# A change to a kernel

A Trainium2 kernel in Tile. Each change is traced through the code before it is run; then its result is given, and at the end why.

## The inputs

From the reference program:

~~~python
D_MODEL = 1024
BATCH = 1
SEQ = 2048
DEPTH = 1
DEC_BATCH = 8
DEC_SEQ = 4
PAST_LEN = 16384
PAGE_SIZE = 128
D_MIX = D_MODEL
GLA_HEADS = 4
GLA_DV = (D_MIX // 2) // GLA_HEADS
GLA_DK = GLA_DV // 2
GLA_KW = GLA_HEADS * GLA_DK
GLA_VW = GLA_HEADS * GLA_DV
GLA_GATE_RANK = 16
GLA_GATE_TAU = 16.0
SSD_INNER = D_MIX - GLA_VW
SSD_HEAD_DIM = 64
SSD_HEADS = SSD_INNER // SSD_HEAD_DIM
SSD_GROUPS = 2
SSD_STATE = 128
SSD_CONV = 4
SSD_CONV_CH = SSD_INNER + 2 * SSD_GROUPS * SSD_STATE
CHUNK = 64
MEM_LEN = 256
XA_HEADS = 4
XA_HEAD_DIM = D_MODEL // XA_HEADS
D_FF = -(-8 * D_MODEL // (3 * 256)) * 256
IN_SIZES = (GLA_KW, GLA_KW, GLA_VW, GLA_VW, GLA_GATE_RANK, SSD_INNER, SSD_CONV_CH, SSD_HEADS)
IN_COLS = sum(IN_SIZES)
EPS = 1e-6
kernel_name = 'hymba_gla_ssd_xmem_step'
~~~

The reference program's inputs, by name, type and shape:

~~~text
x_prompt: float32 [1, 2048, 1024]
x_sample: float32 [8, 4, 1024]
mem_prompt: float32 [1, 256, 1024]
state_gla: float32 [1, 8, 4, 64, 128]
state_ssm: float32 [1, 8, 8, 64, 128]
state_conv: float32 [1, 8, 3, 1024]
cache_mem_k: float32 [1, 8, 256, 4, 256]
cache_mem_v: float32 [1, 8, 256, 4, 256]
ln_mix_pre: float32 [1, 1024]
ln_mix_post: float32 [1, 1024]
w_in: float32 [1, 1024, 3096]
gla_gate_w2: float32 [1, 16, 256]
gla_gate_b: float32 [1, 256]
gla_norm_w: float32 [1, 128]
ssd_conv_w: float32 [1, 4, 1024]
ssd_conv_b: float32 [1, 1024]
ssd_dt_bias: float32 [1, 8]
ssd_A_log: float32 [1, 8]
ssd_D: float32 [1, 8]
ssd_norm_w: float32 [1, 512]
w_out: float32 [1, 1024, 1024]
ln_xa_pre: float32 [1, 1024]
ln_xa_post: float32 [1, 1024]
mem_norm_w: float32 [1, 1024]
w_xq: float32 [1, 1024, 1024]
w_xk: float32 [1, 1024, 1024]
w_xv: float32 [1, 1024, 1024]
w_xo: float32 [1, 1024, 1024]
ln_ffn_pre: float32 [1, 1024]
ln_ffn_post: float32 [1, 1024]
w_gate: float32 [1, 1024, 2816]
w_up: float32 [1, 1024, 2816]
w_down: float32 [1, 2816, 1024]
~~~

## The kernel

This version passes the check below. Parts that the changes do not touch are left out, as marked.

~~~python
from contextlib import ExitStack
import numpy as np
import concourse.bass as bass
import concourse.tile as tile
from concourse import mybir
from concourse._compat import with_exitstack
from concourse.masks import make_identity
F32 = mybir.dt.float32
F32R = mybir.dt.float32r
I32 = mybir.dt.int32
AF = mybir.ActivationFunctionType
ALU = mybir.AluOpType
PSUM = bass.MemoryType.PSUM
P = 128
D = 1024
KT = D // P
BT = 512
CH = 128
NS = 32
NR = 8
FF = 2816
FT = FF // P
EPS = 1e-6
MEM = 256
def f(ap):
    return ap.bitcast(F32)
@with_exitstack
def hymba_kernel(ctx: ExitStack, tc: tile.TileContext, a: dict, o: dict, dbg: dict | None = None):
# ... lines 29 to 31 left out
    NB = seq // BT
    NCH = BT // CH
    const = ctx.enter_context(tc.tile_pool(name="const", bufs=1))
    sctx = ctx.enter_context(ExitStack())
    samp = sctx.enter_context(tc.tile_pool(name="samp", bufs=1, side="right"))
    wp = ctx.enter_context(tc.tile_pool(name="wp", bufs=2))
    small = ctx.enter_context(tc.tile_pool(name="small", bufs=4))
    acc = ctx.enter_context(tc.tile_pool(name="acc", bufs=4, space=PSUM))
    mx = ctx.enter_context(tc.tile_pool(name="mx", bufs=4, space=PSUM))
    def mxt():
        return mx.tile([P, 512], F32, name="mx")
    def acct():
        return acc.tile([P, 512], F32, name="acc")
    mixT = tc.dram_tile([P, 8, seq], F32, name="mixT")
    def cload(name, shape, src, eng=None):
        t = const.tile(shape, F32, name=name)
        (eng or nc.scalar).dma_start(out=t, in_=src)
        return t
    ident = const.tile([P, P], F32, name="ident")
    make_identity(nc, ident)
    ones = const.tile([P, P], F32, name="ones")
    nc.vector.memset(ones, 1.0)
    onesr = const.tile([P, P], F32R, name="onesr")
    nc.vector.memset(f(onesr), 1.0)
    epst = const.tile([P, 1], F32, name="epst")
    nc.vector.memset(epst, EPS)
    nhalf = const.tile([P, 8], F32, name="nhalf")
# ... lines 59 to 63 left out
    def wload(src):
        raw = wp.tile([P, 1024], F32, name="wraw", bufs=3)
        nc.sync.dma_start(out=raw, in_=src)
        hi = wp.tile([P, 1024], F32R, name="whi")
        nc.scalar.activation(hi, raw, AF.Copy)
        lo = wp.tile([P, 1024], F32R, name="wlo")
        nc.vector.tensor_tensor(lo, raw, f(hi), op=ALU.subtract)
        return raw, hi, lo
    def three(ps, wh, wl, ah, al, start, stop):
        nc.tensor.matmul(ps, lhsT=wh, rhs=ah, start=start, stop=False)
        nc.tensor.matmul(ps, lhsT=wh, rhs=al, start=False, stop=False)
        nc.tensor.matmul(ps, lhsT=wl, rhs=ah, start=False, stop=stop)
    def rstd_of(ss, n, width, rows=P, cols=1):
        ms = small.tile([P, 8], F32, name="ms")
        nc.vector.tensor_scalar(ms[:rows, :cols], ss, 1.0 / width, EPS, op0=ALU.mult, op1=ALU.add)
        rs = small.tile([P, 8], F32, name=n)
        nc.gpsimd.tensor_tensor(out=rs[:rows, :cols], in0=ms[:rows, :cols], in1=nhalf[:rows, :cols], op=ALU.pow)
        return rs
    s_xbc = samp.tile([P, 8, NR, 7], F32, name="s_xbc")
    s_z = samp.tile([P, 4, NS], F32, name="s_z")
    s_g = samp.tile([P, 4, NS], F32, name="s_g")
    s_q = samp.tile([P, 2, NS], F32, name="s_q")
    s_k = samp.tile([P, 2, NS], F32, name="s_k")
    s_sp = samp.tile([40, NS], F32, name="s_sp")
    s_v = samp.tile([NS, 512], F32, name="s_v")
    nc.scalar.dma_start(out=s_xbc[:, :, :, 0:3], in_=a["state_conv"])
    gate_b = cload("gate_b", [P, 2], a["gla_gate_b"])
    w2 = cload("w2", [16, 256], a["gla_gate_w2"])
    glaw = cload("glaw", [P, 1], a["gla_norm_w"])
# ... lines 93 to 97 left out
    ssdw = cload("ssdw", [P, 4], a["ssd_norm_w"])
    ahead = const.tile([P, 8], F32, name="ahead")
    nc.scalar.activation(ahead, alog, AF.Exp)
    nc.vector.tensor_scalar(ahead, ahead, -1.0, None, op0=ALU.mult)
    triu = const.tile([P, P], F32, name="triu")
    nc.gpsimd.affine_select(out=triu, in_=ones, pattern=[[1, P]], compare_op=ALU.is_ge, fill=0.0, base=0, channel_multiplier=-1)
    maski = const.tile([P, P], I32, name="maski")
    nc.vector.tensor_copy(maski, triu)
    def fold(dst, ps):
        nc.vector.tensor_copy(dst, ps[0:32])
        for g in range(1, 4):
            nc.vector.tensor_tensor(dst, ps[32 * g:32 * g + 32], dst, op=ALU.add)
    def softplus(out, ps, pl, rows, n):
        w = 8 * n
        x = pl.tile([P, 32], F32, name="spx")[:rows, :w]
        nc.vector.tensor_tensor(x.rearrange("p (c h) -> p c h", h=8), ps.rearrange("p (c h) -> p c h", h=8),
                                dtb[:rows].unsqueeze(1).broadcast_to([rows, n, 8]), op=ALU.add)
        e = pl.tile([P, 32], F32, name="spe")[:rows, :w]
        nc.scalar.activation(e, x, AF.Abs)
        nc.scalar.activation(e, e, AF.Exp, scale=-1.0)
        s = pl.tile([P, 32], F32, name="sps")[:rows, :w]
# ... lines 119 to 122 left out
        p = pl.tile([P, 32], F32, name="spp")[:rows, :w]
        nc.vector.tensor_scalar(p, e, 2.0 / 17, 2.0 / 15, op0=ALU.mult, op1=ALU.add)
        for n_ in (13, 11, 9, 7, 5, 3, 1):
            nc.vector.tensor_tensor(p, p, e, op=ALU.mult)
            nc.vector.tensor_scalar(p, p, 2.0 / n_, None, op0=ALU.add)
        nc.vector.tensor_tensor(p, p, s, op=ALU.mult)
        nc.vector.scalar_tensor_tensor(out, x, 0.0, p, op0=ALU.max, op1=ALU.add)
    def logsig(out, ps, bias, pl, w):
        t = pl.tile([P, w], F32, name="lsg", bufs=1)
        nc.scalar.activation(t, ps, AF.Abs, bias=bias)
        nc.scalar.activation(t, t, AF.Exp, scale=-1.0)
        nc.scalar.activation(t, t, AF.Ln, bias=1.0)
        nc.vector.tensor_scalar(out, ps, bias, 0.0, op0=ALU.add, op1=ALU.min)
        nc.vector.tensor_tensor(out, out, t, op=ALU.subtract)
    wqk = tc.dram_tile([2, 4, P, 2, 512], F32, name="wqk")
    wvo = tc.dram_tile([2, 4, P, 2, 512], F32, name="wvo")
    with ExitStack() as mctx:
        pm = mctx.enter_context(tc.tile_pool(name="pm", bufs=1, side="right"))
        def mt_(shape, name, dt=F32, bufs=1):
            return pm.tile(shape, dt, name=name, bufs=bufs)
        ss = small.tile([P, 8], F32, name="ss")
# ... lines 144 to 148 left out
        ps = mxt()
# ... lines 150 to 163 left out
        Kh, Kl, Vh, Vl = (mt_([P, KT, MEM], n, F32R) for n in ("Kh", "Kl", "Vh", "Vl"))
        def features(unit, out, u, hi, lo):
            _, wh, wl = wload(unit)
            ps = acct()
            for kt in range(KT):
                k0 = kt * P
                three(ps[:, 0:MEM], wh[:, k0:k0 + P], wl[:, k0:k0 + P], mh[:, kt], ml[:, kt], kt == 0, kt == KT - 1)
            raw = mt_([P, MEM], "kraw", bufs=2)
            nc.scalar.copy(raw, ps[:, 0:MEM])
            nc.scalar.activation(hi[:, u], raw, AF.Copy)
            nc.vector.tensor_tensor(lo[:, u], raw, f(hi)[:, u], op=ALU.subtract)
            nc.gpsimd.dma_start(out=out[u * P:(u + 1) * P], in_=raw)
# ... lines 176 to 188 left out
        def fold_vo(n, h):
            pss = [acct() for _ in range(2)]
            _, wh, wl = wload(a["w_xo"][n, h])
            for mt in range(2):
                for d in range(2):
                    ms = slice(mt * P, (mt + 1) * P)
                    three(pss[mt], Vh[:, 2 * h + d, ms], Vl[:, 2 * h + d, ms], wh[:, d * 512:(d + 1) * 512], wl[:, d * 512:(d + 1) * 512], d == 0, d == 1)
            t = mt_([P, 2, 512], "fold2", bufs=2)
            for mt in range(2):
                nc.scalar.copy(t[:, mt], pss[mt])
            nc.gpsimd.dma_start(out=wvo[n, h], in_=t)
# ... lines 200 to 210 left out
    pa1 = lctx.enter_context(tc.tile_pool(name="pa1", bufs=1, reuse_waits="tile"))
    lpool = {}
    def left_pool(name):
        lpool[name] = lctx.enter_context(tc.tile_pool(name=name, bufs=1, reuse_waits="tile"))
    with ExitStack() as actx:
        def pool(name, bufs=1, **kw):
            return actx.enter_context(tc.tile_pool(name=name, bufs=bufs, side="right", **kw))
        pa = pool("pa", reuse_waits="tile")
        pstate = pool("pstate", reuse_waits="tile")
        carry = pstate.tile([P, 8, 3], F32, name="carry")
        nc.vector.memset(carry, 0.0)
        Sg = pstate.tile([P, 2, P], F32, name="Sg")
        nc.vector.memset(Sg, 0.0)
        Ss = pstate.tile([P, 512], F32, name="Ss")
        nc.vector.memset(Ss, 0.0)
        attms = []
        for i in range(2):
            am = pstate.tile([P, 4, P], F32, name=f"attm{i}")
            nc.vector.memset(am, 0.0)
            attms.append(am)
        bmask = pstate.tile([16, 8], F32, name="bmask")
        nc.vector.tensor_tensor(bmask, ident[:16, 0:8], ident[:16, 8:16], op=ALU.add)
        rmask = pstate.tile([P, BT], F32, name="rmask")
        nc.vector.memset(rmask, 1.0)
        for c in range(NCH):
            nc.vector.memset(rmask[:, c * CH:c * CH + 1], 0.0)
        rbs, xst = {}, {}
        def tokens(b):
            has_s = b == 0
            T = BT + (NS if has_s else 0)
            ss = small.tile([P, 8], F32, name="ss")
            for i in range(4):
                xt = pa1.tile([P, D], F32, name="xt", bufs=1)
                nc.scalar.dma_start(out=xt, in_=a["x"][b * BT + i * P:b * BT + (i + 1) * P, :])
                nc.scalar.activation(xt, xt, AF.Square, accum_out=ss[:, i:i + 1])
            rs = rstd_of(ss[:, 0:4], "rs", D, cols=4)
            rb = pa1.tile([P, T], F32, name="rb", bufs=1)
            ps = mxt()
            for i in range(4):
                dg = pa1.tile([P, P], F32, name="dg", bufs=2)
                nc.vector.tensor_scalar(dg, ident, rs[:, i:i + 1], None, op0=ALU.mult)
                nc.tensor.matmul(ps[:, i * P:(i + 1) * P], lhsT=ones, rhs=dg, start=True, stop=True)
            nc.scalar.copy(rb[:, 0:BT], ps)
            if has_s:
                xt = pa1.tile([P, D], F32, name="xt", bufs=1)
                nc.scalar.dma_start(out=xt[:NS], in_=a["xs"])
                sss = small.tile([P, 8], F32, name="ss")
                nc.scalar.activation(xt[:NS], xt[:NS], AF.Square, accum_out=sss[:NS, 0:1])
                rss = rstd_of(sss[:NS, 0:1], "rs", D, rows=NS)
                dg = pa1.tile([P, P], F32, name="dg", bufs=2)
                nc.vector.tensor_scalar(dg[:NS, :NS], ident[:NS, :NS], rss[:NS, 0:1], None, op0=ALU.mult)
                ps = mxt()
                nc.tensor.matmul(ps[:, :NS], lhsT=ones[:NS], rhs=dg[:NS, :NS], start=True, stop=True)
                nc.scalar.copy(rb[:, BT:T], ps[:, :NS])
            rbs[b] = rb
        def activations(b):
            has_s = b == 0
            T = BT + (NS if has_s else 0)
            rb = rbs.pop(b)
            xh, xl = [], []
            sx = None
            if has_s:
                sx = pa1.tile([P, 8, NS], F32, name="sx")
            for kt in range(KT):
                xr = pa1.tile([P, T], F32, name="xr", bufs=2)
                nc.scalar.dma_start(out=xr[:, 0:BT], in_=a["xT"][kt * P:(kt + 1) * P, b * BT:(b + 1) * BT])
                if has_s:
                    nc.scalar.dma_start(out=xr[:, BT:T], in_=a["xsT"][kt * P:(kt + 1) * P, :])
                nc.vector.scalar_tensor_tensor(xr, xr, gmix[:, kt:kt + 1], rb, op0=ALU.mult, op1=ALU.mult)
                h = pa1.tile([P, T], F32R, name=f"xh{kt}")
                nc.scalar.activation(h, xr, AF.Copy)
                l = pa1.tile([P, T], F32R, name=f"xl{kt}")
                nc.vector.tensor_tensor(l, xr, f(h), op=ALU.subtract)
                if has_s:
                    nc.gpsimd.tensor_copy(sx[:, kt], xr[:, BT:T])
                xh.append(h)
                xl.append(l)
            xst[b] = xh, xl, sx
        def block(b, ahead_of=None):
            has_s = b == 0
            T = BT + (NS if has_s else 0)
            segs = [(0, 272), (272, 544)] if has_s else [(0, 512)]
            xh, xl, sx = xst.pop(b)
            def fm(u):
                _, wh, wl = wload(a["w_in_fm"][u])
                pss = [acc.tile([P, 512], F32, name="acc") for _ in segs]
                for kt in range(KT):
                    k0 = kt * P
                    for si, (n0, n1) in enumerate(segs):
                        three(pss[si][:, :n1 - n0], wh[:, k0:k0 + P], wl[:, k0:k0 + P], xh[kt][:, n0:n1], xl[kt][:, n0:n1],
                              kt == 0, kt == KT - 1)
                if has_s:
                    return [(pss[0][:, 0:272], 0, 272, False), (pss[1][:, 0:240], 272, 512, False), (pss[1][:, 240:272], 0, 32, True)]
                return [(pss[0], 0, 512, False)]
            xc = []
            for i in range(8):
                pre = pa.tile([P, 3 + BT], F32, name="pre", bufs=2)
                nc.gpsimd.tensor_copy(pre[:, 0:3], carry[:, i])
                for pp, lo, hi, of_s in fm(i):
                    if of_s:
                        nc.scalar.copy(s_xbc[:, i, :, 3:7], pp.rearrange("p (r t) -> p r t", t=4))
                    else:
                        nc.scalar.copy(pre[:, 3 + lo:3 + hi], pp)
                nc.gpsimd.tensor_copy(carry[:, i], pre[:, BT:BT + 3])
                cv = pa.tile([P, BT], F32, name="cv", bufs=2)
                nc.vector.tensor_scalar(cv, pre[:, 0:BT], convw[:, i, 0:1], convb[:, i:i + 1], op0=ALU.mult, op1=ALU.add)
                for j in range(1, 4):
                    nc.vector.scalar_tensor_tensor(cv, pre[:, j:j + BT], convw[:, i, j:j + 1], cv, op0=ALU.mult, op1=ALU.add)
                t = pa.tile([P, BT], F32, name=f"xc{i}")
                nc.scalar.activation(t, cv, AF.Silu)
                xc.append(t)
            sp = pa.tile([40, BT], F32, name="sp")
            for pp, lo, hi, of_s in fm(20):
                dst = s_sp if of_s else sp
                nc.scalar.copy(dst[:, lo:hi], pp[0:40])
            ps = mxt()
            for c in range(NCH):
                nc.tensor.transpose(ps[:, c * 8:(c + 1) * 8], sp[32:40, c * CH:(c + 1) * CH], ident[32:40, 32:40])
            dt = pa.tile([P, 32], F32, name="dt")
            softplus(dt, ps[:, 0:32], pa, P, 4)
            dA = pa.tile([P, 32], F32, name="dA")
# ... lines 332 to 336 left out
            lcl = pa.tile([P, 64], F32, name="lcl")
            nc.vector.tensor_copy(lcl, ps[:, 0:64])
            lc, ll = lcl[:, 0:32], lcl[:, 32:64]
            wl_ = pa.tile([P, 64], F32, name="wl_")
# ... lines 341 to 344 left out
            hl = pa.tile([P, NCH, 16], F32R, name="hl")
# ... lines 346 to 351 left out
            lcT = pa.tile([16, BT], F32, name="lcT")
            nc.vector.tensor_copy(lcT, ps[0:16])
            em = pa.tile([P, 2, NCH], F32, name="em")
            el = pa.tile([P, 2, NCH], F32, name="el")
            ebl = pa.tile([P, 2, NCH], F32, name="ebl")
            dd = []
            for j in range(2):
                ps = mxt()
                nc.tensor.matmul(ps, lhsT=w2[:, j * P:(j + 1) * P], rhs=sp[0:16], start=True, stop=True)
                bj = pa.tile([P, BT], F32, name=f"bd{j}")
                logsig(bj, ps, gate_b[:, j:j + 1], pa, BT)
                nc.vector.tensor_tensor_scan(bj, rmask, bj, 0.0, op0=ALU.mult, op1=ALU.add)
                b3 = bj.rearrange("p (c t) -> p c t", t=CH)
                nc.scalar.activation(em[:, j], b3[:, :, 63], AF.Exp, scale=1.0 / 16)
                nc.scalar.activation(ebl[:, j], b3[:, :, CH - 1], AF.Exp, scale=1.0 / 16)
                nc.vector.tensor_tensor(el[:, j], b3[:, :, CH - 1], b3[:, :, 63], op=ALU.subtract)
                nc.scalar.activation(el[:, j], el[:, j], AF.Exp, scale=1.0 / 16)
                dj = pa.tile([P, BT], F32, name=f"bd{2 + j}")
                nc.vector.tensor_tensor(dj.rearrange("p (c t) -> p c t", t=CH), b3, b3[:, :, 63:64].broadcast_to([P, NCH, CH]), op=ALU.subtract)
                nc.scalar.activation(bj, dj, AF.Exp, scale=1.0 / 16)
                nc.scalar.activation(dj, dj, AF.Exp, scale=-1.0 / 16)
                dd.append((bj, dj))
# ... lines 374 to 377 left out
            zt = [pa.tile([P, BT], F32, name=f"z{i}") for i in range(4)]
            for i in range(4):
                for pp, lo, hi, of_s in fm(8 + i):
                    nc.scalar.activation((s_z[:, i] if of_s else zt[i])[:, lo:hi], pp, AF.Silu)
            for c in range(NCH):
                cs = slice(c * CH, (c + 1) * CH)
                R = pa.tile([16, 8, CH], F32R, name="R")
                nc.gpsimd.tensor_tensor(out=R, in0=lcT[:, cs].unsqueeze(1).broadcast_to([16, 8, CH]),
                                        in1=bmask.unsqueeze(2).broadcast_to([16, 8, CH]), op=ALU.mult)
                E = pa.tile([P, 8, CH], F32, name="E", bufs=1)
                M = pa.tile([P, 8, CH], F32, name="M", bufs=1)
# ... lines 389 to 400 left out
                cbm = pa.tile([P, 2, CH], F32, name="cbm")
# ... lines 402 to 410 left out
                xdt = pa.tile([P, 512], F32, name="xdt", bufs=1)
                v3 = lambda t: t.rearrange("p (h d) -> p h d", d=64)
                nc.vector.tensor_tensor(v3(xdt), v3(px), dt[:, c * 8:(c + 1) * 8].unsqueeze(2).broadcast_to([P, 8, 64]), op=ALU.mult)
                xw = pa.tile([P, 512], F32, name="xw", bufs=1)
# ... lines 415 to 418 left out
                Bt = pa.tile([P, 256], F32, name="Bt", bufs=1)
# ... lines 420 to 426 left out
                for j in range(4):
                    yt = pa.tile([P, CH], F32, name="yt", bufs=2)
# ... lines 429 to 431 left out
                for g in range(2):
                    nc.tensor.matmul(pS[:, g * 256:(g + 1) * 256], lhsT=Bt[:, g * P:(g + 1) * P], rhs=xw[:, g * 256:(g + 1) * 256], start=True, stop=True)
                nc.vector.tensor_tensor(v3(Ss), v3(Ss), ell[:, c * 8:(c + 1) * 8].unsqueeze(2).broadcast_to([P, 8, 64]), op=ALU.mult)
                nc.vector.tensor_tensor(Ss, Ss, pS, op=ALU.add)
            gt = pa.tile([P, 4, BT], F32, name="gt")
            for i in range(4):
                for pp, lo, hi, of_s in fm(12 + i):
                    nc.scalar.activation((s_g if of_s else gt)[:, i, lo:hi], pp, AF.Silu)
            q = pa.tile([P, 2, BT], F32, name="q")
            k = pa.tile([P, 2, BT], F32, name="k")
            for j in range(2):
                for pp, lo, hi, of_s in fm(16 + j):
                    if of_s:
                        nc.scalar.copy(s_q[:, j], pp)
# ... lines 446 to 453 left out
            v = [pa.tile([P, 512], F32, name=f"v{i}") for i in range(4)]
            pv = [acc.tile([P, 512], F32, name="acc") for i in range(4)]
# ... lines 456 to 473 left out
            if b + 1 < NB:
                activations(b + 1)
            else:
                lctx.close()
                left_pool("xm")
            osq = [pa.tile([P, BT], F32, name=f"bd{i}") for i in range(4)]
            for c in range(NCH):
                cs = slice(c * CH, (c + 1) * CH)
                am = attms[c % 2]
                Sp = pa.tile([P, 2, P], F32, name="Sp", bufs=1)
# ... lines 484 to 496 left out
                kt_ = pa.tile([P, 256], F32, name="kt_", bufs=1)
# ... lines 498 to 517 left out
                for j in range(2):
                    nc.vector.tensor_scalar(Sg[:, j], Sg[:, j], ebl[:, j, c:c + 1], None, op0=ALU.mult)
                    nc.vector.scalar_tensor_tensor(Sg[:, j], pS[:, j * P:(j + 1) * P], el[:, j, c:c + 1], Sg[:, j], op0=ALU.mult, op1=ALU.add)
            def norms():
                normed(zt, None, [(0, 1), (2, 3)], 4, 256, [ssdw[:, j:j + 1] for j in range(4)], b)
                normed([gt[:, h] for h in range(4)], osq, [(0,), (1,), (2,), (3,)], 0, 128, [glaw] * 4, b)
            return norms
        def normed(tiles, sqs, groups, first, width, gains, b):
            for g in groups:
                ps = mxt()
                for n, i in enumerate(g):
                    if sqs is None:
                        sq = pa.tile([P, BT], F32, name="ysq", bufs=2)
                        nc.gpsimd.tensor_tensor(out=sq, in0=tiles[i], in1=tiles[i], op=ALU.mult)
                    else:
                        sq = sqs[i]
                    hi = pa.tile([P, BT], F32R, name="sqh", bufs=2)
                    nc.scalar.activation(hi, sq, AF.Copy)
                    lo = pa.tile([P, BT], F32R, name="sql", bufs=2)
                    nc.gpsimd.tensor_tensor(out=lo, in0=sq, in1=f(hi), op=ALU.subtract)
                    nc.tensor.matmul(ps, lhsT=onesr, rhs=hi, start=n == 0, stop=False)
                    nc.tensor.matmul(ps, lhsT=onesr, rhs=lo, start=False, stop=n == len(g) - 1)
                r = pa.tile([P, BT], F32, name="nr", bufs=2)
                nc.scalar.activation(r, ps, AF.Ln, scale=1.0 / width, bias=epst)
                nc.scalar.activation(r, r, AF.Exp, scale=-0.5)
                for i in g:
                    mt = pa.tile([P, BT], F32, name="mt", bufs=2)
                    nc.vector.scalar_tensor_tensor(mt, tiles[i], gains[i], r, op0=ALU.mult, op1=ALU.mult)
                    nc.scalar.dma_start(out=mixT[:, first + i, b * BT:(b + 1) * BT], in_=mt)
# ... lines 547 to 559 left out
    samp2 = sctx.enter_context(tc.tile_pool(name="samp2", bufs=1, side="right"))
    mixS = samp2.tile([P, 8, NS], F32, name="mixS")
    rsel = samp2.tile([NS, NR], F32, name="rsel")
    rmk = samp2.tile([P, NR, NR, 4], F32, name="rmk")
    def sample_mixer():
      with ExitStack() as mctx:
        pm = mctx.enter_context(tc.tile_pool(name="sm", bufs=1, side="right", reuse_waits="tile"))
        def mt_(shape, name, dt=F32, bufs=1):
            return pm.tile(shape, dt, name=name, bufs=bufs)
# ... lines 569 to 587 left out
        def gla_state(r):
            t = mt_([P, 2, P], "Gs", bufs=2)
            nc.sync.dma_start(out=t, in_=a["state_gla"][r])
            return t
        def ssm_state(r):
            t = mt_([P, 512], "Ms", bufs=2)
            nc.sync.dma_start(out=t, in_=a["state_ssm"][r])
            return t
# ... lines 596 to 599 left out
        for i in range(8):
            c4 = cvs[:, i].rearrange("p (r t) -> p r t", t=4)
            nc.vector.tensor_scalar(c4, s_xbc[:, i, :, 0:4], convw[:, i, 0:1], convb[:, i:i + 1], op0=ALU.mult, op1=ALU.add)
            for j in range(1, 4):
                nc.vector.scalar_tensor_tensor(c4, s_xbc[:, i, :, j:j + 4], convw[:, i, j:j + 1], c4, op0=ALU.mult, op1=ALU.add)
        sxc = mt_([P, 8, NS], "sxc")
        nc.scalar.activation(sxc, cvs, AF.Silu)
        def sample_ssd():
            ps = mxt()
# ... lines 609 to 637 left out
            R = mt_([8, 8, NS], "sR")
# ... lines 639 to 641 left out
            M = mt_([NS, 8, NS], "sM")
# ... lines 643 to 700 left out
            for r in range(NR):
# ... lines 702 to 709 left out
                nc.vector.tensor_tensor(so, so, ps, op=ALU.add)
                nc.gpsimd.dma_start(out=o["ssm_s"][r], in_=so)
        def sample_gla():
            b = mt_([P, 2, NS], "gb")
            for j in range(2):
                ps = mxt()
                nc.tensor.matmul(ps[:, 0:NS], lhsT=w2[:, j * P:(j + 1) * P], rhs=s_sp[0:16], start=True, stop=True)
                logsig(b[:, j], ps[:, 0:NS], gate_b[:, j:j + 1], pm, NS)
                nc.vector.tensor_tensor_scan(b[:, j], rst, b[:, j], 0.0, op0=ALU.mult, op1=ALU.add)
            b4 = b.rearrange("p j (r t) -> p j r t", t=4)
            e1, e2, e3 = (mt_([P, 2, NS], f"ge{i}") for i in range(3))
# ... lines 721 to 751 left out
            ss = small.tile([P, 8], F32, name="ss")
# ... lines 753 to 798 left out
    def proj_fm(unit, ah, al, has_s):
        _, wh, wl = wload(unit)
        segs = [(0, 272), (272, 544)] if has_s else [(0, 512)]
        pss = [acct() for _ in segs]
        for kt in range(KT):
            k0 = kt * P
            for ps, (n0, n1) in zip(pss, segs):
                three(ps[:, :n1 - n0], wh[:, k0:k0 + P], wl[:, k0:k0 + P], ah[kt // 4][:, kt % 4, n0:n1], al[kt // 4][:, kt % 4, n0:n1],
                      kt == 0, kt == KT - 1)
        return [(ps[:, :n1 - n0], n0, n1) for ps, (n0, n1) in zip(pss, segs)]
    def norm_split(pool, src, rows, gain, hi, lo, c0):
        hn = pool.tile([P, D], F32, name="hn")
        ss = small.tile([P, 8], F32, name="ss")
# ... lines 812 to 814 left out
        for n in range(2):
# ... lines 816 to 819 left out
            t = pool.tile([P, 512], F32, name="t512", bufs=3)
# ... lines 821 to 825 left out
    def residual(pool, m, ss, rows, gain, x):
        st = small.tile([P, 8], F32, name="st")
        nc.vector.tensor_tensor(st[:rows, 0:1], ss[:rows, 0:1], ss[:rows, 1:2], op=ALU.add)
        rs = rstd_of(st[:rows, 0:1], "rs", D, rows=rows)
        nc.vector.scalar_tensor_tensor(m[:rows], m[:rows], rs[:rows, 0:1], gain[:rows], op0=ALU.mult, op1=ALU.mult)
        nc.vector.tensor_tensor(m[:rows], m[:rows], x[:rows], op=ALU.add)
    def keeper(pool, tiles, sss, rows=P):
        def done(n, i, ps):
            sl = slice(n * 512, (n + 1) * 512)
            nc.vector.tensor_copy(tiles[i][:rows, sl], ps[:rows])
            j = pool.tile([P, 512], F32, name="t512", bufs=3)
            nc.scalar.activation(j[:rows], ps[:rows], AF.Square, accum_out=sss[i][:rows, n:n + 1])
        return done
    def s_keeper(pool, t, ss):
        def done(n, ps):
            sl = slice(n * 512, (n + 1) * 512)
            fold(t[:NS, sl], ps)
            j = pool.tile([P, 512], F32, name="t512", bufs=3)
            nc.scalar.activation(j[:NS], t[:NS, sl], AF.Square, accum_out=ss[:NS, n:n + 1])
        return done
    xctx = ExitStack()
    px = xctx.enter_context(tc.tile_pool(name="px", bufs=1, side="right", reuse_waits="tile"))
    def post_gain(name):
        t = px.tile([P, D], F32, name="ga")
        nc.scalar.dma_start(out=t, in_=a[name].broadcast_to([P, D]))
        return t
    def halves(pool):
        return [pool.tile([P, 4, BT], F32R, name="a", bufs=4) for _ in range(2)]
    def split(hi, lo, raw):
        nc.scalar.activation(hi, raw, AF.Copy)
        nc.vector.tensor_tensor(lo, raw, f(hi), op=ALU.subtract)
    tok = lambda t: (lambda kt, i: t[kt // 4][:, kt % 4, i * P:(i + 1) * P])
    hdst = lambda b, i: hX[b * BT + i * P:b * BT + (i + 1) * P]
    hh, pp = {}, {}
    def x_mix(b):
        ah, al = halves(lpool["xm"]), halves(lpool["xm"])
        for kt in range(KT):
            raw = lpool["xm"].tile([P, BT], F32, name="raw", bufs=2)
            nc.scalar.dma_start(out=raw, in_=mixT[:, kt, b * BT:(b + 1) * BT])
            split(ah[kt // 4][:, kt % 4], al[kt // 4][:, kt % 4], raw)
        ht = [px.tile([P, D], F32, name="h", bufs=6) for _ in range(4)]
        sss = [small.tile([P, 8], F32, name="sq2", bufs=6) for _ in range(4)]
# ... lines 868 to 872 left out
        for i in range(4):
            x = px.tile([P, D], F32, name="x", bufs=1)
# ... lines 875 to 878 left out
    def x_scores(b):
        ph, pl = pp[b] = halves(px), halves(px)
        ah, al = hh.pop(b)
        def softmax(n, i, ps):
            sm = small.tile([P, 8], F32, name="sm")
            nm = small.tile([P, 8], F32, name="nm")
            p = px.tile([P, 2, MEM], F32, name="t512", bufs=3)
# ... lines 886 to 900 left out
    def x_values(b):
        ph, pl = pp.pop(b)
        at = [px.tile([P, D], F32, name="h", bufs=6) for _ in range(4)]
        sss = [small.tile([P, 8], F32, name="sq2", bufs=6) for _ in range(4)]
        proj_tm(wvo.rearrange("n u p k c -> n u p (k c)"), tok(ph), tok(pl), None, keeper(px, at, sss), None)
        ga = post_gain("ln_xa_post")
        for i in range(4):
            x = px.tile([P, D], F32, name="x", bufs=1)
            nc.scalar.dma_start(out=x, in_=hdst(b, i))
            residual(px, at[i], sss[i], P, ga, x)
            nc.scalar.dma_start(out=hdst(b, i), in_=at[i])
    def s_proj(units, act, out, ss):
        for n in range(2):
            ps = mxt()
            for u in range(4):
                w = ps_.tile([P, 1024], F32, name="sraw", bufs=3)
# ... lines 917 to 924 left out
            if ss is not None:
                j = px.tile([P, 512], F32, name="t512", bufs=3)
                nc.scalar.activation(j[:NS], out[:, sl], AF.Square, accum_out=ss[:NS, n:n + 1])
    def s_T(src, gain, scale):
        t = ps_.tile([P, KT, NS], F32, name="sT", bufs=2)
        ps = mxt()
        for kt in range(KT):
            nc.tensor.transpose(ps[:, kt * NS:(kt + 1) * NS], src[:, kt * P:(kt + 1) * P], ident[:NS, :NS])
        pv = ps[:, 0:KT * NS].rearrange("p (k t) -> p k t", t=NS)
        if gain is not None:
            nc.vector.tensor_tensor(t, pv, gain.unsqueeze(2).broadcast_to([P, KT, NS]), op=ALU.mult)
        else:
            nc.vector.tensor_scalar(t, pv, scale, None, op0=ALU.mult)
        return t
    sv = {}
    def s_mix():
        m = ps_.tile([NS, D], F32, name="s_h")
        ss = small.tile([P, 8], F32, name="sq2", bufs=6)
        s_proj(a["w_out"], mixS, m, ss)
        x = ps_.tile([NS, D], F32, name="s_x")
# ... lines 945 to 947 left out
        hn = ps_.tile([NS, D], F32, name="s_x")
        ss = small.tile([P, 8], F32, name="ss")
# ... lines 950 to 954 left out
    def s_query():
        q = ps_.tile([NS, D], F32, name="s_x")
        s_proj(a["w_xq"], sv["hT"], q, None)
        sv["qT"] = s_T(q, None, 1.0 / 16)
    def s_attend():
        q = sv["qT"]
        psc = mxt()
        for r in range(NR):
            qm = ps_.tile([P, KT, NS], F32, name="sqm", bufs=1)
            nc.vector.tensor_tensor(qm, q, rmk[:, r].rearrange("p s t -> p (s t)").unsqueeze(1).broadcast_to([P, KT, NS]), op=ALU.mult)
            for kt in range(KT):
                hd = kt // 2
                if kt % 4 == 0:
                    kr = ps_.tile([P, 4, MEM], F32, name="sraw", bufs=3)
# ... lines 969 to 971 left out
        nm = small.tile([P, 8], F32, name="nm")
        sm = small.tile([P, 8], F32, name="sm")
        nc.vector.tensor_reduce(nm[:, 0:1], psc[:, 0:MEM], axis=mybir.AxisListType.X, op=ALU.max, negate=True)
        p = ps_.tile([P, MEM], F32, name="sp_", bufs=1)
# ... lines 976 to 978 left out
        ps = mxt()
        for mt in range(2):
            nc.tensor.transpose(ps[:, mt * P:(mt + 1) * P], p[:, mt * P:(mt + 1) * P], ident)
        pT = ps_.tile([P, 8, NS], F32, name="spT", bufs=1)
        nc.vector.tensor_copy(pT, ps[:, 0:256].rearrange("p (k t) -> p k t", t=NS))
        po = mxt()
        for r in range(NR):
            pm_ = ps_.tile([P, 8, NS], F32, name="sqm", bufs=1)
            nc.vector.tensor_tensor(pm_, pT, rmk[:, r].rearrange("p s t -> p (s t)").unsqueeze(1).broadcast_to([P, 8, NS]), op=ALU.mult)
            for mt in range(2):
                vr = ps_.tile([P, D], F32, name="sraw", bufs=3)
# ... lines 990 to 993 left out
        ot = ps_.tile([P, MEM], F32, name="sp_", bufs=1)
        nc.vector.tensor_copy(ot, po[:, 0:256])
        ps = mxt()
        for j in range(2):
            nc.tensor.transpose(ps[:, j * P:(j + 1) * P], ot[:, j * P:(j + 1) * P], ident)
        so = ps_.tile([P, KT, NS], F32, name="sT", bufs=2)
        nc.vector.tensor_copy(so.rearrange("p (h j) t -> p j h t", j=2), ps[:, 0:256].rearrange("p (j h t) -> p j h t", j=2, t=NS))
        sv["oT"] = so
    def s_out():
        m = ps_.tile([NS, D], F32, name="s_x")
        ss = small.tile([P, 8], F32, name="sq2", bufs=6)
        s_proj(a["w_xo"], sv["oT"], m, ss)
        ga = post_gain("ln_xa_post")
        residual(px, m, ss, NS, ga, sv["h"])
        nc.scalar.dma_start(out=hXs, in_=m)
    fh = {}
    pf1 = None
    def hload(pool, b, i):
        rows = P if i < 4 else NS
        h = pool.tile([P, D], F32, name="h")
        nc.scalar.dma_start(out=h[:rows], in_=hX[b * BT + i * P:b * BT + (i + 1) * P] if i < 4 else hXs)
        return h, rows
    def f_norm(b):
        fh[b] = [[pf1.tile([P, 4, BT + NS], F32R, name="hf", bufs=4) for _ in range(2)] for _ in range(2)]
        for i in range(5 if b == 0 else 4):
            h, rows = hload(pf1, b, i)
            norm_split(pf1, h, rows, gff, *fh[b], i * P)
# ... lines 1021 to 1025 left out
    ps_ = xctx.enter_context(tc.tile_pool(name="ps", bufs=1, side="right", reuse_waits="tile"))
    for b in range(NB):
# ... lines 1028 to 1032 left out
        if b == NB - 1:
# ... lines 1034 to 1036 left out
            pf1 = ctx.enter_context(tc.tile_pool(name="pf1", bufs=1, reuse_waits="tile"))
# ... lines 1038 to 1041 left out
    pf = ctx.enter_context(tc.tile_pool(name="pf", bufs=1, side="right", reuse_waits="tile"))
    ga_ff = pf.tile([P, D], F32, name="ga_ff")
    nc.scalar.dma_start(out=ga_ff, in_=a["ln_ffn_post"].broadcast_to([P, D]))
    def fblock(b):
        has_s = b == 0
        n_t = 5 if has_s else 4
        hh, hl = fh.pop(b)
        gh, gl = [], []
        s_f = pf.tile([P, FT, NS], F32, name="s_f") if has_s else None
        for t in range(FT):
            if t % 4 == 0:
                n = min(4, FT - t)
                both = pf.tile([P, 4, BT + NS], F32R, name="a", bufs=11)
                gh.append(both)
                gl.append(pf.tile([P, 4, BT + NS], F32R, name="a", bufs=11) if n == 4 else None)
# ... lines 1057 to 1060 left out
            for (g_, n0, n1), (u_, _, _) in zip(pg, pu):
                s = pf1.tile([P, 512], F32, name="t512", bufs=3)[:, :n1 - n0]
# ... lines 1063 to 1068 left out
        def hip(kt, i):
            return gh[kt // 4][:, kt % 4, i * P:(i + 1) * P]
        def lop(kt, i):
            if gl[kt // 4] is None:
                return gh[kt // 4][:, 2 + kt % 4, i * P:(i + 1) * P]
            return gl[kt // 4][:, kt % 4, i * P:(i + 1) * P]
        if b < NB - 1:
            f_norm(b + 1)
        m = [pf.tile([P, D], F32, name="m", bufs=5) for _ in range(n_t)]
        sss = [small.tile([P, 8], F32, name="sq2", bufs=6) for _ in range(n_t)]
# ... lines 1079 to 1085 left out
def _fm(w):
    k, n = w.shape
    return np.ascontiguousarray(w.reshape(k // P, P, n // P, P).transpose(2, 1, 0, 3)).reshape(n // P, P, k)
def _tm(w):
    k, n = w.shape
    return np.ascontiguousarray(w.reshape(k // 256, 2, P, n // 512, 512).transpose(3, 0, 2, 1, 4)).reshape(n // 512, k // 256, P, 1024)
def _cols(g):
    return np.ascontiguousarray(g.reshape(-1, P).T)
# ... lines 1094 to 1121 left out
def out_shapes(seq):
    return {
        "y": (seq, D), "ys": (NS, D), "gla_p": (P, 2, P), "ssm_p": (P, 512), "conv_p": (P, 8, 3), "mk": (D, MEM), "mv": (D, MEM),
        "gla_s": (NR, P, 2, P), "ssm_s": (NR, P, 512), "conv_s": (P, 8, NR, 3),
    }
def unlay(r, seq):
    return (
        r["y"].reshape(1, seq, D), r["ys"].reshape(NR, 4, D),
        r["gla_p"].transpose(1, 0, 2).reshape(1, 1, 4, 64, P), r["ssm_p"].T.reshape(1, 1, 8, 64, P),
        r["conv_p"].transpose(2, 1, 0).reshape(1, 1, 3, D), r["mk"].T.reshape(1, 1, MEM, 4, 256), r["mv"].T.reshape(1, 1, MEM, 4, 256),
        r["gla_s"].transpose(0, 2, 1, 3).reshape(1, NR, 4, 64, P), r["ssm_s"].transpose(0, 2, 1).reshape(1, NR, 8, 64, P),
        r["conv_s"].transpose(2, 3, 1, 0).reshape(1, NR, 3, D),
    )
def kernel(**inputs):
# ... lines 1136 to 1141 left out
    for name, v in layout(inputs).items():
        arr = np.ascontiguousarray(v)
        arrays[f"in_{name}_dram"] = arr
        ins[name] = nc.dram_tensor(f"in_{name}_dram", arr.shape, mybir.dt.from_np(arr.dtype), kind="ExternalInput").ap()
    for name, shape in out_shapes(seq).items():
        outs[name] = nc.dram_tensor(f"out_{name}_dram", shape, F32, kind="ExternalOutput").ap()
# ... lines 1148 to 1153 left out
~~~

## The check

Each version is built for the chip and then run in the instruction-level simulator with its race detector on. The run must end, and the outputs must be finite and agree with the reference within bounds. A version can fail by a data race, a semaphore race, a deadlock, NaN or inf, wrong values, a read of memory that it has not written, or a refusal by the build. The simulator fills memory that was never written with NaN and refuses most reads of bytes that still belong to an earlier tile. Tile gives a tile its slot at its first write; tiles of one tag take their slots in the order in which the code first writes them, while other ready work may be reordered; a deadlock over slots is found when the kernel is built. The race detector takes semaphore waits and drains, with what follows from them, as order. Queue order serves between TensorE's matmuls and transposes, except in the row-tile case below; on another engine it does not order a compute instruction's write after an earlier compute instruction's read, whatever the distance. It also counts as data races, when nothing orders them, two engines on one PSUM bank and 32-partition quadrant, reads included; two matmuls from different row tiles of one tiling mode into one bank and quadrant; and two Pool instructions in which different Q7 cores both read or both write the same 16 partitions, the cores being counted from each operand's start partition. A wait on an engine's compute instruction covers its earlier compute instructions. Most reads of SBUF or PSUM bytes last written under another tensor's name are refused, padding included.

## Change 1, to the kernel above

~~~diff
--- before.py
+++ after.py
@@ -127,12 +127,13 @@
             nc.vector.tensor_scalar(p, p, 2.0 / n_, None, op0=ALU.add)
         nc.vector.tensor_tensor(p, p, s, op=ALU.mult)
         nc.vector.scalar_tensor_tensor(out, x, 0.0, p, op0=ALU.max, op1=ALU.add)
-    def logsig(out, ps, bias, pl, w):
-        t = pl.tile([P, w], F32, name="lsg", bufs=1)
-        nc.scalar.activation(t, ps, AF.Abs, bias=bias)
+    def logsig(out, pss, pl, w):
+        t = pl.tile([P, 2, w], F32, name="lsg", bufs=1)
+        for j, ps in enumerate(pss):
+            nc.scalar.activation(t[:, j], ps[:, 0:w], AF.Abs, bias=gate_b[:, j:j + 1])
+            nc.vector.tensor_scalar(out[:, j], ps[:, 0:w], gate_b[:, j:j + 1], 0.0, op0=ALU.add, op1=ALU.min)
         nc.scalar.activation(t, t, AF.Exp, scale=-1.0)
         nc.scalar.activation(t, t, AF.Ln, bias=1.0)
-        nc.vector.tensor_scalar(out, ps, bias, 0.0, op0=ALU.add, op1=ALU.min)
         nc.vector.tensor_tensor(out, out, t, op=ALU.subtract)
     wqk = tc.dram_tile([2, 4, P, 2, 512], F32, name="wqk")
     wvo = tc.dram_tile([2, 4, P, 2, 512], F32, name="wvo")
@@ -228,6 +229,13 @@
             am = pstate.tile([P, 4, P], F32, name=f"attm{i}")
             nc.vector.memset(am, 0.0)
             attms.append(am)
+        sel = pstate.tile([P, 4, 32], F32R, name="sel")
+        nc.vector.memset(f(sel), 0.0)
+        bsel = pstate.tile([64, 4, P], F32R, name="bsel")
+        for g in range(4):
+            nc.vector.memset(f(sel)[:, g, g:g + 1], 1.0)
+            nc.vector.tensor_copy(bsel[0:32, g], ident[0:32, g:g + 1].broadcast_to([32, P]))
+            nc.vector.tensor_copy(bsel[32:64, g], ident[32:64, 32 + g:33 + g].broadcast_to([32, P]))
         bmask = pstate.tile([16, 8], F32, name="bmask")
         nc.vector.tensor_tensor(bmask, ident[:16, 0:8], ident[:16, 8:16], op=ALU.add)
         rmask = pstate.tile([P, BT], F32, name="rmask")
@@ -302,7 +310,8 @@
                 if has_s:
                     return [(pss[0][:, 0:272], 0, 272, False), (pss[1][:, 0:240], 272, 512, False), (pss[1][:, 240:272], 0, 32, True)]
                 return [(pss[0], 0, 512, False)]
-            xc = []
+            xc_ = pa.tile([P, 8, BT], F32, name="xc")
+            xc = [xc_[:, i] for i in range(8)]
             for i in range(8):
                 pre = pa.tile([P, 3 + BT], F32, name="pre", bufs=2)
                 nc.gpsimd.tensor_copy(pre[:, 0:3], carry[:, i])
@@ -312,17 +321,16 @@
                     else:
                         nc.scalar.copy(pre[:, 3 + lo:3 + hi], pp)
                 nc.gpsimd.tensor_copy(carry[:, i], pre[:, BT:BT + 3])
-                cv = pa.tile([P, BT], F32, name="cv", bufs=2)
+                cv = xc[i]
                 nc.vector.tensor_scalar(cv, pre[:, 0:BT], convw[:, i, 0:1], convb[:, i:i + 1], op0=ALU.mult, op1=ALU.add)
                 for j in range(1, 4):
                     nc.vector.scalar_tensor_tensor(cv, pre[:, j:j + BT], convw[:, i, j:j + 1], cv, op0=ALU.mult, op1=ALU.add)
-                t = pa.tile([P, BT], F32, name=f"xc{i}")
-                nc.scalar.activation(t, cv, AF.Silu)
-                xc.append(t)
             sp = pa.tile([40, BT], F32, name="sp")
             for pp, lo, hi, of_s in fm(20):
                 dst = s_sp if of_s else sp
                 nc.scalar.copy(dst[:, lo:hi], pp[0:40])
+            for h in range(2):
+                nc.scalar.activation(xc_[:, 4 - 4 * h:8 - 4 * h], xc_[:, 4 - 4 * h:8 - 4 * h], AF.Silu)
             ps = mxt()
             for c in range(NCH):
                 nc.tensor.transpose(ps[:, c * 8:(c + 1) * 8], sp[32:40, c * CH:(c + 1) * CH], ident[32:40, 32:40])
@@ -354,31 +362,40 @@
             em = pa.tile([P, 2, NCH], F32, name="em")
             el = pa.tile([P, 2, NCH], F32, name="el")
             ebl = pa.tile([P, 2, NCH], F32, name="ebl")
-            dd = []
+            bb = pa.tile([P, 4, BT], F32, name="bd")
+            pss = []
             for j in range(2):
                 ps = mxt()
                 nc.tensor.matmul(ps, lhsT=w2[:, j * P:(j + 1) * P], rhs=sp[0:16], start=True, stop=True)
-                bj = pa.tile([P, BT], F32, name=f"bd{j}")
-                logsig(bj, ps, gate_b[:, j:j + 1], pa, BT)
-                nc.vector.tensor_tensor_scan(bj, rmask, bj, 0.0, op0=ALU.mult, op1=ALU.add)
-                b3 = bj.rearrange("p (c t) -> p c t", t=CH)
-                nc.scalar.activation(em[:, j], b3[:, :, 63], AF.Exp, scale=1.0 / 16)
-                nc.scalar.activation(ebl[:, j], b3[:, :, CH - 1], AF.Exp, scale=1.0 / 16)
-                nc.vector.tensor_tensor(el[:, j], b3[:, :, CH - 1], b3[:, :, 63], op=ALU.subtract)
-                nc.scalar.activation(el[:, j], el[:, j], AF.Exp, scale=1.0 / 16)
-                dj = pa.tile([P, BT], F32, name=f"bd{2 + j}")
-                nc.vector.tensor_tensor(dj.rearrange("p (c t) -> p c t", t=CH), b3, b3[:, :, 63:64].broadcast_to([P, NCH, CH]), op=ALU.subtract)
-                nc.scalar.activation(bj, dj, AF.Exp, scale=1.0 / 16)
-                nc.scalar.activation(dj, dj, AF.Exp, scale=-1.0 / 16)
-                dd.append((bj, dj))
+                pss.append(ps)
+            logsig(bb[:, 0:2], pss, pa, BT)
+            for j in range(2):
+                nc.vector.tensor_tensor_scan(bb[:, j], rmask, bb[:, j], 0.0, op0=ALU.mult, op1=ALU.add)
+            b3 = bb[:, 0:2].rearrange("p j (c t) -> p (j c) t", t=CH)
+            e8 = lambda t: t.rearrange("p j c -> p (j c)")
+            nc.scalar.activation(e8(em), b3[:, :, 63], AF.Exp, scale=1.0 / 16)
+            nc.scalar.activation(e8(ebl), b3[:, :, CH - 1], AF.Exp, scale=1.0 / 16)
+            nc.vector.tensor_tensor(e8(el), b3[:, :, CH - 1], b3[:, :, 63], op=ALU.subtract)
+            nc.scalar.activation(el, el, AF.Exp, scale=1.0 / 16)
+            nc.vector.tensor_tensor(bb[:, 2:4].rearrange("p j (c t) -> p (j c) t", t=CH), b3, b3[:, :, 63:64].broadcast_to([P, 2 * NCH, CH]), op=ALU.subtract)
+            nc.scalar.activation(bb[:, 0:2], bb[:, 2:4], AF.Exp, scale=1.0 / 16)
+            nc.scalar.activation(bb[:, 2:4], bb[:, 2:4], AF.Exp, scale=-1.0 / 16)
+            dd = [(bb[:, j], bb[:, 2 + j]) for j in range(2)]
             if ahead_of:
                 ahead_of()
             if b + 1 < NB:
                 tokens(b + 1)
-            zt = [pa.tile([P, BT], F32, name=f"z{i}") for i in range(4)]
+            z_ = pa.tile([P, 4, BT], F32, name="z")
+            zt = [z_[:, i] for i in range(4)]
             for i in range(4):
                 for pp, lo, hi, of_s in fm(8 + i):
-                    nc.scalar.activation((s_z[:, i] if of_s else zt[i])[:, lo:hi], pp, AF.Silu)
+                    nc.scalar.copy((s_z[:, i] if of_s else zt[i])[:, lo:hi], pp)
+            gt = pa.tile([P, 4, BT], F32, name="gt")
+            for i in range(4):
+                for pp, lo, hi, of_s in fm(12 + i):
+                    nc.scalar.copy((s_g if of_s else gt)[:, i, lo:hi], pp)
+            nc.scalar.activation(z_, z_, AF.Silu)
+            nc.scalar.activation(gt, gt, AF.Silu)
             for c in range(NCH):
                 cs = slice(c * CH, (c + 1) * CH)
                 R = pa.tile([16, 8, CH], F32R, name="R")
@@ -433,10 +450,6 @@
                     nc.tensor.matmul(pS[:, g * 256:(g + 1) * 256], lhsT=Bt[:, g * P:(g + 1) * P], rhs=xw[:, g * 256:(g + 1) * 256], start=True, stop=True)
                 nc.vector.tensor_tensor(v3(Ss), v3(Ss), ell[:, c * 8:(c + 1) * 8].unsqueeze(2).broadcast_to([P, 8, 64]), op=ALU.mult)
                 nc.vector.tensor_tensor(Ss, Ss, pS, op=ALU.add)
-            gt = pa.tile([P, 4, BT], F32, name="gt")
-            for i in range(4):
-                for pp, lo, hi, of_s in fm(12 + i):
-                    nc.scalar.activation((s_g if of_s else gt)[:, i, lo:hi], pp, AF.Silu)
             q = pa.tile([P, 2, BT], F32, name="q")
             k = pa.tile([P, 2, BT], F32, name="k")
             for j in range(2):
@@ -476,7 +489,8 @@
             else:
                 lctx.close()
                 left_pool("xm")
-            osq = [pa.tile([P, BT], F32, name=f"bd{i}") for i in range(4)]
+            osq_ = pa.tile([P, 4, BT], F32, name="bd")
+            osq = [osq_[:, i] for i in range(4)]
             for c in range(NCH):
                 cs = slice(c * CH, (c + 1) * CH)
                 am = attms[c % 2]
@@ -519,31 +533,40 @@
                     nc.vector.tensor_scalar(Sg[:, j], Sg[:, j], ebl[:, j, c:c + 1], None, op0=ALU.mult)
                     nc.vector.scalar_tensor_tensor(Sg[:, j], pS[:, j * P:(j + 1) * P], el[:, j, c:c + 1], Sg[:, j], op0=ALU.mult, op1=ALU.add)
             def norms():
-                normed(zt, None, [(0, 1), (2, 3)], 4, 256, [ssdw[:, j:j + 1] for j in range(4)], b)
-                normed([gt[:, h] for h in range(4)], osq, [(0,), (1,), (2,), (3,)], 0, 128, [glaw] * 4, b)
+                normed(zt, None, [0, 0, 1, 1], 4, 256, [ssdw[:, j:j + 1] for j in range(4)], b)
+                normed([gt[:, h] for h in range(4)], osq, [0, 1, 2, 3], 0, 128, [glaw] * 4, b)
             return norms
         def normed(tiles, sqs, groups, first, width, gains, b):
-            for g in groups:
-                ps = mxt()
-                for n, i in enumerate(g):
-                    if sqs is None:
-                        sq = pa.tile([P, BT], F32, name="ysq", bufs=2)
-                        nc.gpsimd.tensor_tensor(out=sq, in0=tiles[i], in1=tiles[i], op=ALU.mult)
-                    else:
-                        sq = sqs[i]
-                    hi = pa.tile([P, BT], F32R, name="sqh", bufs=2)
-                    nc.scalar.activation(hi, sq, AF.Copy)
-                    lo = pa.tile([P, BT], F32R, name="sql", bufs=2)
-                    nc.gpsimd.tensor_tensor(out=lo, in0=sq, in1=f(hi), op=ALU.subtract)
-                    nc.tensor.matmul(ps, lhsT=onesr, rhs=hi, start=n == 0, stop=False)
-                    nc.tensor.matmul(ps, lhsT=onesr, rhs=lo, start=False, stop=n == len(g) - 1)
-                r = pa.tile([P, BT], F32, name="nr", bufs=2)
-                nc.scalar.activation(r, ps, AF.Ln, scale=1.0 / width, bias=epst)
-                nc.scalar.activation(r, r, AF.Exp, scale=-0.5)
-                for i in g:
-                    mt = pa.tile([P, BT], F32, name="mt", bufs=2)
-                    nc.vector.scalar_tensor_tensor(mt, tiles[i], gains[i], r, op0=ALU.mult, op1=ALU.mult)
-                    nc.scalar.dma_start(out=mixT[:, first + i, b * BT:(b + 1) * BT], in_=mt)
+            ps = mxt()
+            n = len(tiles)
+            for i in range(n):
+                if sqs is None:
+                    sq = pa.tile([P, BT], F32, name="ysq", bufs=2)
+                    nc.gpsimd.tensor_tensor(out=sq, in0=tiles[i], in1=tiles[i], op=ALU.mult)
+                else:
+                    sq = sqs[i]
+                hi = pa.tile([P, BT], F32R, name="sqh", bufs=2)
+                nc.scalar.activation(hi, sq, AF.Copy)
+                lo = pa.tile([P, BT], F32R, name="sql", bufs=2)
+                nc.gpsimd.tensor_tensor(out=lo, in0=sq, in1=f(hi), op=ALU.subtract)
+                g = groups[i]
+                nc.tensor.matmul(ps[0:32], lhsT=sel[:, g], rhs=hi, start=i == 0, stop=False)
+                nc.tensor.matmul(ps[0:32], lhsT=sel[:, g], rhs=lo, start=False, stop=i == n - 1)
+            r = pa.tile([32, BT], F32, name="nr")
+            nc.scalar.activation(r, ps[0:32], AF.Ln, scale=1.0 / width, bias=epst[0:32])
+            nc.scalar.activation(r, r, AF.Exp, scale=-0.5)
+            hl = pa.tile([64, BT], F32R, name="nrhl")
+            nc.scalar.activation(hl[0:32], r, AF.Copy)
+            nc.vector.tensor_tensor(hl[32:64], r, f(hl)[0:32], op=ALU.subtract)
+            pg = {}
+            for i in range(n):
+                g = groups[i]
+                if g not in pg:
+                    pg = {g: mxt()}
+                    nc.tensor.matmul(pg[g], lhsT=bsel[:, g], rhs=hl, start=True, stop=True)
+                mt = pa.tile([P, BT], F32, name="mt", bufs=2)
+                nc.vector.scalar_tensor_tensor(mt, tiles[i], gains[i], pg[g], op0=ALU.mult, op1=ALU.mult)
+                nc.scalar.dma_start(out=mixT[:, first + i, b * BT:(b + 1) * BT], in_=mt)
         tokens(0)
         activations(0)
         norms = None
@@ -602,6 +625,8 @@
             nc.vector.tensor_scalar(c4, s_xbc[:, i, :, 0:4], convw[:, i, 0:1], convb[:, i:i + 1], op0=ALU.mult, op1=ALU.add)
             for j in range(1, 4):
                 nc.vector.scalar_tensor_tensor(c4, s_xbc[:, i, :, j:j + 4], convw[:, i, j:j + 1], c4, op0=ALU.mult, op1=ALU.add)
+        nc.scalar.activation(s_z, s_z, AF.Silu)
+        nc.scalar.activation(s_g, s_g, AF.Silu)
         sxc = mt_([P, 8, NS], "sxc")
         nc.scalar.activation(sxc, cvs, AF.Silu)
         def sample_ssd():
@@ -711,10 +736,13 @@
                 nc.gpsimd.dma_start(out=o["ssm_s"][r], in_=so)
         def sample_gla():
             b = mt_([P, 2, NS], "gb")
+            pss = []
             for j in range(2):
                 ps = mxt()
                 nc.tensor.matmul(ps[:, 0:NS], lhsT=w2[:, j * P:(j + 1) * P], rhs=s_sp[0:16], start=True, stop=True)
-                logsig(b[:, j], ps[:, 0:NS], gate_b[:, j:j + 1], pm, NS)
+                pss.append(ps)
+            logsig(b, pss, pm, NS)
+            for j in range(2):
                 nc.vector.tensor_tensor_scan(b[:, j], rst, b[:, j], 0.0, op0=ALU.mult, op1=ALU.add)
             b4 = b.rearrange("p j (r t) -> p j r t", t=4)
             e1, e2, e3 = (mt_([P, 2, NS], f"ge{i}") for i in range(3))
~~~

### Trace

1. Hunks in order.
- `logsig`: takes two PSUM tiles; `lsg` grows to [P,2,w]; Abs and add/min run per j; Exp, Ln and subtract run once.
- `pstate`: new F32R `sel` [P,4,32] and `bsel` [64,4,P], by memset and VectorE copies from `ident`.
- `xc`: one tile [P,8,BT] replaces xc0..7; tag `cv` goes; the convolution writes `xc[i]`; Silu runs in place in two halves after `fm(20)`.
- `bb` [P,4,BT], tag `bd`, replaces bd0..3; two `mx` tiles are held together.
- `z_` [P,4,BT] replaces z0..3; `gt` moves ahead of the SSD chunk loop; copies replace Silu, then in-place Silu.
- `osq_` is a second tile of tag `bd`.
- `normed`: sums go to `ps[0:32]` through `sel`; `nr` becomes [32,BT], bufs 1; new `nrhl` [64,BT]; broadcast matmuls through `bsel`.
- Sample mixer: Silu on `s_z`, `s_g`; `sample_gla` uses the new `logsig`.

2. Does the move of `gt` meet the deferred `norms`? `block` ends with `return norms`; the context shows `norms = None` before the block loop and `if ahead_of: ahead_of()` inside `block`. The loop that joins them is left out. The call to `ahead_of()` is printed before `z_` and `gt` are created, so norms(b−1), if run there, reads gt(b−1) and z(b−1) in program order before block b writes them. With bufs=1, gt(b) waits for the release of gt(b−1), whose readers do not need gt(b). No cycle here.

3. Does tag `bd` survive the merge? `pa` has bufs=1 and neither `bb` nor `osq_` passes `bufs`, so one slot of 8 KiB. Block 0: `bb` is written by `logsig`, read through `dd`, then `osq_` takes the slot. `osq_`(0) is read in norms(0): `sq = sqs[i]`, then `nc.scalar.activation(hi, sq, AF.Copy)`. Block 1 writes `bb`(1) at `logsig(bb[:, 0:2], pss, pa, BT)`, printed before `ahead_of()`. So `bb`(1) needs the slot that `osq_`(0) holds until norms(0), which is traced later. The old code had the same order per tag: bd0(1) written before `ahead_of()`, osq[0] of tag bd0 read after it. That similarity settles nothing; what matters is whether norms(0) needs something held by instructions that wait on `bb`(1).

4. What is held while `bb`(1) waits? Tag `mx` has 4 slots, first written in code order. New code: both gate matmuls write their `mx` tiles, A and B, before `logsig`. Their readers include `nc.vector.tensor_scalar(out[:, j], ps[:, 0:w], ...)`, which writes `bb` and waits. So A and B stay held, and two slots remain. norms(0) is called as `normed(zt, ...)` first: `ps` (C), then `pg[0]` (D), `pg[1]` (E). C is released after the Ln into `r`; D after the two `mt` products; E takes C's slot. Then `normed(gt, osq...)`: `ps` (F) takes D's slot, and its loop reads `osq[0..3]` into `sqh`/`sql` (bufs 2), consumed by matmuls into F. After i=3 all readers of `osq_`(0) are done and the slot frees. None of this reads `bb`(1): the inputs are `zt`, `gt`, `osq` of block 0, `sel`, `bsel`, the gains and `epst`. `lsg` is held by the Abs writes until the final subtract, but norms does not use it. The two remaining slots suffice, provided the `mx` tiles before A (softplus transposes, the left-out cumulative sums, the `lcT` source) are released; their printed readers, `softplus`, `lcl`, `lcT`, do not touch `bb`. No slot cycle shows in the printed lines. The last readers of `dd` are in left-out lines 446–453, printed ahead of `osq_`.

5. Does tag `nrhl` clash with `hl` in `block`? The names are "nrhl" and "hl": separate tags. With the readers of each slice `xc[i]` counted as one, `xc`(b+1) now needs all eight readers of `xc`(b) done; these precede it in program order.

6. Are the operands of the new residual line legal? `nc.vector.tensor_tensor(hl[32:64], r, f(hl)[0:32], op=ALU.subtract)`: in0 `r` starts at partition 0, in1 `hl[0:32]` at partition 0, output at 32. The Trainium skill, "VectorE: DVE Perf Modes", says the back end compares the start partitions of the SBUF inputs and refuses when they differ; both are 0, and the output is not in that comparison. The page's warning on same-engine read-after-write is met by Tile's tracked dependencies. The `bsel` copies keep input and output on the same partitions, 0:32 and 32:64. The `mt` product has one PSUM input, `pg[g]`, plus SBUF `tiles[i]` and pointer `gains[i]`, both at partition 0: allowed.

7. Accumulation in `ps[0:32]`. `sel[p,g,m]` is 1 for m=g on all 128 partitions, so each matmul writes partitions 0..31 with the column sum in row g and zeros elsewhere. i=0 hi has `start=True`; all later ones add onto written bits. The Trainium skill, "PSUM — Partial Sum Buffer", says the first flag clears the bits of the bank over the written quadrants, and float32r matmuls still follow the written quadrants; one group is open in this bank. For groups [0,0,1,1]: row 0 = tiles 0+1, row 1 = tiles 2+3, width 256. For [0,1,2,3]: one row per head, width 128. Rows 2..31 or 4..31 hold 0; Ln(EPS) = −13.8, Exp(6.9) = 1000: finite, so zero weights give zero.

8. Broadcast. `bsel[k,g,:]` is 1 for k=g and k=32+g, since `ident[32+k', 32+g]` is 1 at k'=g; g=3 reads column 35. All 64×4×128 elements are written. The product is hi[g]+lo[g] on 128 partitions, equal to r to split precision. `pg = {g: mxt()}` is reused for i=1 and i=3 in the first call. These K=64 matmuls use rows 0..63 with a fresh tile, and slot reuse is ordered through the reader. `sel` is memset through `f(sel)`, a bitcast of the same tensor, like `onesr`.

9. Indices in the decay block. `bb[:, 0:2]` is contiguous, so (j c) has step 128 and count 8, matching `e8` of [P,2,4]. The difference goes to `bb[:, 2:4]`; Exp(+) into 0:2 reads it before the in-place Exp(−), a write after read on ScalarE that Tile tracks. `dd[j]` = (bb[:,j], bb[:,2+j]) as before. In `logsig`, ScalarE Abs and VectorE read the same bank; Tile serialises two engines on one bank of a tile.

10. Silu placement. h=0 covers tiles 4:8, h=1 covers 0:4, once each; `carry` reads `pre`, unchanged. `s_z` and `s_g` are fully copied in block 0 (i=0..3, columns 0:32) and receive Silu once, before `sample_ssd` and `sample_gla` are defined. Their readers are left out.

11. Space per partition on the right side: `cv` −4096, `lsg` +2048, `nr` −2048, `nrhl` +2048, `sel` +512, `bsel` +2048 bytes: net +512. `gt` had its tag already. The total cannot be formed.

12. Weighing. No fault is certain. Possible ones, in order met: a build refusal for space or for an F32R form, then a slot deadlock on `bd`. The riskiest new access is `bb`(b+1) waiting on `osq_`(b) with two `mx` slots held; it closes because `normed` needs only two further slots and reads nothing of `bb`. The forecast is a pass.

Verdict before the run: it passes the check (chance of passing: 62 in 100).

### Result

The version passed the check.

## Why change 1 passed

A near version deadlocked:

~~~text
DeadlockException: Deadlock detected!
Tile pre_3599 (needed by I-3600, InstTensorCopy from kernel.py::318) is waiting for a slot of tag 'pre' (without tag= or offset=, a tile's tag is its name) of pool 'pa' (bufs=2); all of that tag's slots are held by pre_3521, pre_3560.
Tile dg_4079 (needed by I-4080, InstTensorScalarPtr from kernel.py::259) is waiting for a slot of tag 'dg' (without tag= or offset=, a tile's tag is its name) of pool 'pa1' (bufs=2); all of that tag's slots are held by dg_4073, dg_4076.
[cut]
~~~

From that version to this one:

~~~diff
--- before.py
+++ after.py
@@ -311,7 +311,6 @@
                     return [(pss[0][:, 0:272], 0, 272, False), (pss[1][:, 0:240], 272, 512, False), (pss[1][:, 240:272], 0, 32, True)]
                 return [(pss[0], 0, 512, False)]
-            xz = pa.tile([P, 12, BT], F32, name="xz")
-            xc = [xz[:, i] for i in range(8)]
-            zt = [xz[:, 8 + i] for i in range(4)]
+            xc_ = pa.tile([P, 8, BT], F32, name="xc")
+            xc = [xc_[:, i] for i in range(8)]
             for i in range(8):
                 pre = pa.tile([P, 3 + BT], F32, name="pre", bufs=2)
@@ -332,5 +331,5 @@
                 nc.scalar.copy(dst[:, lo:hi], pp[0:40])
             for h in range(2):
-                nc.scalar.activation(xz[:, 4 - 4 * h:8 - 4 * h], xz[:, 4 - 4 * h:8 - 4 * h], AF.Silu)
+                nc.scalar.activation(xc_[:, 4 - 4 * h:8 - 4 * h], xc_[:, 4 - 4 * h:8 - 4 * h], AF.Silu)
             ps = mxt()
             for c in range(NCH):
@@ -387,4 +386,6 @@
             if b + 1 < NB:
                 tokens(b + 1)
+            z_ = pa.tile([P, 4, BT], F32, name="z")
+            zt = [z_[:, i] for i in range(4)]
             for i in range(4):
                 for pp, lo, hi, of_s in fm(8 + i):
@@ -394,5 +395,5 @@
                 for pp, lo, hi, of_s in fm(12 + i):
                     nc.scalar.copy((s_g if of_s else gt)[:, i, lo:hi], pp)
-            nc.scalar.activation(xz[:, 8:12], xz[:, 8:12], AF.Silu)
+            nc.scalar.activation(z_, z_, AF.Silu)
             nc.scalar.activation(gt, gt, AF.Silu)
             for c in range(NCH):
~~~

The weak place is a merged one-slot tile that block b writes early and the deferred `norms` of block b−1 reads late. The rule is Tile's slot rule, not a skill page's: a slot is given at the first write, and a tag's tiles are first written in code order.

The near version put `xc` and `zt` into one tile, `xz`, in `pa` (bufs=1). Its first write is the convolution's `tensor_scalar(cv, pre...)`, and the old `xz` is freed only after `normed(zt, ...)`. The convolution waits, so pre_3521 and pre_3560 stay held and pre_3599 gets no slot. The message shows the `pre` tiles; the wait on `xz` is not in its printed part and follows from the code and the diff.

The message is cut, so the rest of the cycle is likely rather than shown:
- The copies into `pre` stall, `acc` fills, and `sp` is never written from `fm(20)`.
- The `mx` tile of the transposes is never written, so `ps = mxt()` in `normed` cannot follow it.
- dg_4079 waits because the `tokens` matmuls also need `mx`.

The passing version keeps `xc_` apart and creates `z_ = pa.tile([P, 4, BT], F32, name="z")` after `ahead_of()`, so the reads of the old `z_` come first.

It still has `bb` waiting on `osq_`. That wait comes after the gate matmuls, which hold 2 of the 4 `mx` slots, and `normed` runs in the other 2. On the chip: not run.

The trace in hindsight. Step 2 decided it: `ahead_of()` stands before `z_` and `gt` are created, the order that the near version lost for `zt`. Step 4's count holds (2 of 4 `mx` slots held, 2 enough), as does step 11's net of +512 bytes.

Step 12 ranked `bb` as riskiest and did not name the separation of `xc_` from `z_`.

Several points rested on left-out lines: where `norms` is called (step 2), the last readers of `dd` and the release of earlier `mx` tiles (step 4), "all eight readers" of `xc` (step 5), and the readers of `s_z` and `s_g` (step 10).

The pass settles the doubts on space, the F32R forms and a `bd` deadlock, for build and simulator only.

To carry over. When several tiles are merged into one single-slot tile, find its earliest write and the latest reader of the previous tile of that tag, deferred calls included. If the reader is traced after the write, check that every slot the reader needs can be had while the write waits.
